# A change to a kernel

A Trainium2 kernel in raw Bass. Each change is traced through the code before it is run; then its result is given, and at the end why.

## The inputs

From the reference program:

~~~python
D_MODEL = 1024
BATCH = 1
SEQ = 256
DEPTH = 1
CONV_A_WIDTH = 512
CONV_A_K = 3
DN_HEADS = 8
DN_DK = 128
DN_DV = 128
DN_CONV_K = 5
CHUNK = 64
DN_QK = DN_HEADS * DN_DK
DN_VW = DN_HEADS * DN_DV
N_BRANCH = 2
D_FF = 2816
N_MOD = 9
EPS = 1e-6
SPLIT_SIZES = (
    CONV_A_WIDTH,
    CONV_A_WIDTH,
    CONV_A_WIDTH,
    2 * DN_QK + DN_VW,
    DN_VW,
    4 * DN_HEADS,
    N_BRANCH * D_MODEL,
)
IN_COLS = sum(SPLIT_SIZES)
SPLIT_OFFSETS = tuple(int(v) for v in np.cumsum(SPLIT_SIZES)[:-1])
DEPTH_2 = 2
N_MIXERS = 2
N_ATTN_LAYERS = (DEPTH_2 + 1) // 2
N_MLSTM_LAYERS = DEPTH_2 // 2
DA_HEADS = 8
DA_HEAD_DIM = 64
DA_V_DIM = 2 * DA_HEAD_DIM
DA_PROJ = 3 * DA_HEADS * 2 * DA_HEAD_DIM
Q_BLOCK = 128
REL_BUCKETS = 32
REL_MAX_DIST = 128
ML_HEADS = 4
ML_V_DIM = D_MODEL // ML_HEADS
ML_QK_DIM = ML_V_DIM // 2
ML_CHUNK = 64
CONV_WIDTH = 4
ML_QK_WIDTH = 2 * ML_HEADS * ML_QK_DIM
ML_V_WIDTH = ML_HEADS * ML_V_DIM
D_FF_2 = 4 * D_MODEL
_drawn_inputs = setup_inputs
def setup_inputs(seed=0):
    out = dict(first_inputs(seed))
    for name, value in second_inputs(seed + 1).items():
        if name != "x":
            out[name + "_2"] = value
    return out
def setup_inputs(seed=0):
    import zlib
    import numpy as np
    out = dict(_drawn_inputs(seed))
    spreads = {}
    factors = {'norm_ffn1': 4.169,
     'dn_norm': 8.0,
     'norm_ffn2': 7.014,
     'attn_lambda_q1_2': 8.0,
     'mlstm_norm_2': 2.844,
     'mlstm_b_i_2': 64.0,
     'mlstm_conv_b_2': 33.446,
     'mlstm_head_norm_2': 3.848}
    for name, (base, spread) in spreads.items():
        noise = np.random.default_rng([zlib.crc32(name.encode()), seed]).standard_normal(out[name].shape)
        drawn = base * np.exp(spread * noise) if base else spread * noise
        out[name] = __import__('jax').numpy.asarray(drawn.astype(out[name].dtype))
    for name, factor in factors.items():
        out[name] = (out[name] * factor).astype(out[name].dtype)
    return out
~~~

## The kernel

This version passes the check below. Parts that the changes do not touch are left out, as marked.

~~~python
from contextlib import ExitStack
import concourse.bass as bass
import numpy as np
from concourse import mybir
F32 = mybir.dt.float32
F32R = mybir.dt.float32r
ALU = mybir.AluOpType
ACT = mybir.ActivationFunctionType
AX = mybir.AxisListType
P = 128
S = 256
D = 1024
KD = D // P
# ... lines 14 to 19 left out
CH = 64
# ... lines 21 to 26 left out
ML_H = 4
SLAB = 256
SLOTS = 4
HALVES = 4
# ... lines 31 to 37 left out
def constants():
    r = np.arange(P)
    half, loc = r // CH, r % CH
# ... lines 41 to 78 left out
    after = np.where(k[None, :] >= q[:, None], 0.0, NEG)
# ... lines 80 to 88 left out
class Chain:
    def __init__(self, engine, sem):
        self.engine, self.sem, self.n = engine, sem, 0
    def link(self, instruction):
        instruction.then_inc(self.sem, 1)
        self.n += 1
        self.engine.wait_ge(self.sem, self.n)
class Follow:
    def __init__(self, engine, sem):
        self.engine, self.sem, self.n = engine, sem, {}
    def next(self, name, steps=1):
        self.n[name] = self.n.get(name, 0) + steps
        self.engine.wait_ge(self.sem(name), self.n[name])
class Plan:
    def __init__(self):
        self.slab, self.slabs, self.loads, self.sums, self.key = {}, [], [], {}, []
        self.uses, self.due = [0, 0, 0, 0], []
        self.shared, self.seen = {}, {0: 0, 1: 0, 10: 0}
    def weight(self, key, w, k0, nk, col, wide=False):
        self.slab[key] = len(self.slabs)
# ... lines 109 to 114 left out
        if key[0] in ("ada", "mod") and key[1] in APART:
            b = 5 if key[0] == "ada" else 6
            at = b - 4
        elif key in (("m0d", 0), ("m1d", 0)):
# ... lines 119 to 121 left out
        elif key[0] in PAIRED:
# ... lines 123 to 144 left out
    def bank(self, *key):
        return self.sums[key]
def make_plan(A):
    plan = Plan()
# ... lines 149 to 155 left out
    plan.ada(1, False, halves=(0,))
    plan.due = [("ada", 3)]
# ... lines 158 to 193 left out
    for kind, key in FIRST + FILL:
# ... lines 195 to 228 left out
    for kind, j in MSLABS:
# ... lines 230 to 238 left out
MSLABS = ([("mqk", 0), ("mqk", 2), ("mvo", 0), ("mqk", 1), ("mvo", 1), ("mqk", 3)]
          + [("mvo", j) for j in range(2, 8)])
# ... lines 241 to 247 left out
def with_ada(items, pairs):
    out = []
    for i, item in enumerate(items):
# ... lines 251 to 266 left out
def build(nc, A, out):
# ... lines 268 to 271 left out
    plan = make_plan(A)
# ... lines 273 to 276 left out
    with ctx:
# ... lines 278 to 280 left out
        w_hi = [at(f"w_hi{i}", [P, 4, SLAB], F32R, (32 + 4 * i) * KB) for i in range(HALVES)]
        w_lo = [at(f"w_lo{i}", [P, 4, SLAB], F32R, (48 + 4 * i) * KB) for i in range(HALVES)]
        hT = at("hT", [P, KD, S], F32, 64 * KB)
        u_hl = at("u_hl", [P, KD, 2, S], F32R, 72 * KB)
        u_hi, u_lo = u_hl[:, :, 0, :], u_hl[:, :, 1, :]
# ... lines 286 to 290 left out
        def sm(name, shape, dt=F32):
            nonlocal o
            x = at(name, shape, dt, o)
            o += (4 * int(np.prod(shape[1:])) + 31) // 32 * 32
            return x
        prm = sm("prm", [P, 3 * P])
        modc = sm("modc", [P, NMOD * KD])
        cact = sm("cact", [P, KD])
        cpad = sm("cpad", [P, KD, 32])
        gcol = sm("gcol", [P, 4 * KD])
        wg2g = sm("wg2g", [P, KD, 2 * ML_H])
        cc = sm("cc", [P, 4])
# ... lines 303 to 308 stand in the diff
        lamv = sm("lamv", [P, 4, 64])
        lam = sm("lam", [P, 8])
        stat = sm("stat", [P, 48])
        bif = sm("bif", [4, 2])
        wg2 = sm("wg2", [P, KD, 2 * ML_H])
        wba = sm("wba", [P, KD, 4 * HD])
        act_mark = sm("act_mark", [P, 1])
        big = (o + 31) // 32 * 32
        def cs(name):
            a, n = C_at[name]
            return cst[:, a:a + n]
# ... lines 320 to 327 left out
        sq2 = [at(f"sq2_{i}", [P, 2, S], F32, big + x * KB) for i, x in enumerate((70, 72, 74, 64))]
# ... lines 329 to 372 left out
        aT = [at(f"aT{i}", [P, 384], F32, big + x * KB) for i, x in enumerate((55, 80, 82, 84, 70, 71.5, 73, 74.5))]
# ... lines 374 to 382 left out
        vo = at("vo", [P, 16, S], F32, big + 8 * KB)
        vt3 = at("vt3", [P, 2, 8, P], F32, big + 24 * KB)
# ... lines 385 to 387 left out
        acol = at("acol", [P, 2, 2 * ML_H], F32, big + 50 * KB)
        ss2 = at("ss2", [P, 2 * ML_H], F32, big + 51 * KB)
        den2 = at("den2", [P, 2 * ML_H], F32, big + 51 * KB + 64)
        dsq2 = at("dsq2", [P, 2 * ML_H], F32, big + 51 * KB + 128)
# ... lines 392 to 402 left out
        def bank(i):
            return ps[i][:, :]
        def two_heads(b, part):
            return bank(b)[:, part * S:(part + 1) * S].rearrange("q (h c) -> q h c", h=2)
        def two(b):
            return bank(b).rearrange("p (k t) -> p k t", k=2)
        SEM = {}
        def s(name):
            if name not in SEM:
                SEM[name] = ctx.enter_context(nc.semaphore(name))
            return SEM[name]
        raw_loaded = [s(f"raw_loaded{r}") for r in range(SLOTS)]
        bank_free = {b: s(f"bank_free{b}") for b in (0, 1, 3, 5, 6, 10, 13)}
        halves_done = s("halves_done")
# ... lines 417 to 439 left out
        def kparts(nk):
            return (range(0, min(4, nk)), range(4, nk))
# ... lines 442 to 445 left out
        def raw_half(n, h):
# ... lines 447 to 450 left out
            ks = kparts(nk)[h]
# ... lines 452 to 456 left out
        def low_ready(n, h):
            if h:
                return s("lo_ready1"), sum(raw_half(m, 1)[1] for m in range(n + 1))
            if by_pool(n):
                return s("lo_ready_pool"), by_gpsimd.index(n) + 1
            return s("lo_ready0"), by_vector.index(n) + 1
# ... lines 463 to 474 left out
        LATE = NORMS[3:]
        MID = {"f1": 0, "f2": 11, "m0": 22, "m1": 38}
        @block.sync
        def _(sp):
            def load(i):
                kind, n = plan.loads[i]
                r = i % SLOTS
                if i >= SLOTS:
# ... lines 483 to 489 left out
                    else:
                        for h in range(2):
                            sem, count = low_ready(m, h)
                            sp.wait_ge(sem, count)
# ... lines 494 to 505 left out
            for i in range(len(plan.loads)):
# ... lines 507 to 514 left out
                if 17 <= i < 21:
                    j, n = i - 17, ("a_log_fwd", "a_log_bwd", "dt_bias_fwd", "dt_bias_bwd")[i - 17]
                    sp.dma_start(abc[:, j, :], A[n].broadcast_to([P, HD])).then_inc(s("abc_in"), 16)
                if 21 <= i < 25:
                    j, n = i - 21, ("q1", "q2", "k1", "k2")[i - 21]
                    sp.dma_start(lamv[:, j, :], A[f"attn_lambda_{n}_2"].broadcast_to([P, 64])).then_inc(s("small_in"), 16)
# ... lines 521 to 536 left out
        def _(pool):
            pool.memset(cpad, 0.0).then_inc(s("cpad_zero"), 1)
            for n in range(LAST + 1):
                for h in ((0, 1) if by_pool(n) else (1,)):
                    src, k = raw_half(n, h)
                    half = (2 * n + h) % HALVES
                    pool.wait_ge(hi_ready, 2 * n + h + 1)
                    for kt in range(k):
                        pool.tensor_tensor(w_lo[half][:, kt, :], src[:, kt, :], w_hi[half][:, kt, :].bitcast(F32),
                                           ALU.subtract).then_inc(low_ready(n, h)[0], 1)
                if plan.key[n][0] == "aqkv" and 4 <= AQKV.index(plan.key[n][1]) < 8:
# ... lines 548 to 553 left out
                    for k in (2 * c, 2 * c + 1):
                        pool.wait_ge(s("first_gain"), k + 1)
                        pool.tensor_tensor(hT[:, k, :], hT[:, k, :], rstd, ALU.mult).then_inc(s("first_h"), 1)
        @block.tensor
        def _(pe):
            def open_bank(*key):
                b, before = plan.bank(*key)
                if before:
                    pe.wait_ge(bank_free[b], before)
                for other, n in plan.shared.get(key, ()):
                    pe.wait_ge(bank_free[other], n)
                return b
            def ada_sums(p, halves=(0, 1)):
                b = open_bank("ada", p) if 0 in halves else plan.bank("ada", p)[0]
                for a in halves:
                    r = arrived(pe, ("ada", 2 * p + a))
                    for k in range(4):
                        mm = pe.matmul(bank(b)[32 * k:32 * k + 32, :], cpad[:, 4 * a + k, :], raw4[r][:, k, :],
                                       start=(a == 0), stop=(a == 1), skip_group_check=True)
                    mm.then_inc(s("ada_sums"), 1)
            def mod_sums(p):
                if p in BY_VECTOR:
                    pe.wait_ge(s("row_sums"), 2 * BY_VECTOR.index(p) + 2)
                else:
                    b, before = plan.bank("ada", p)
                    pe.wait_ge(bank_free[b], before + 1)
                b = open_bank("mod", p)
                for q in range(4):
                    x = row_at(p)[:, q * P:(q + 1) * P]
                    if p in BY_VECTOR:
                        mm = pe.matmul(bank(b)[:, q:q + 1], x, cs("ones")[:, 0:1], start=True, stop=True, skip_group_check=True)
# ... lines 585 to 590 stand in the diff
                sem, count = low_ready(n, h)
                ks = range(0, 4) if wide else kparts(nk)[h]
                if h == 0:
                    pe.wait_ge(sem, count)
                by_tile = ready and ready[2] == 1
                for m, kt in [(m, kt) for kt in ks for m in range(2)] if by_tile else [(m, kt) for m in range(2) for kt in ks]:
                    if m == 0 and kt in between:
                        between[kt]()
                    if m == 0 and h:
                        pe.wait_ge(sem, count - (ks.stop - 1 - kt))
                    if m == 0 and ready and kt % ready[2] == 0:
                        pe.wait_ge(ready[0], ready[1] + (k0 + kt) // ready[2] + 1)
                    x, y = (w[i][:, kt - ks.start, m * P:(m + 1) * P] for w in (w_hi, w_lo))
                    z = hl(k0 + kt)
                    if b >= 10:
                        o = bank(b - 10 + m)
                        pe.matmul(two(b - 10 + m), x, z, start=(first and kt == ks.start), stop=False,
                                  skip_group_check=True)
                        mm = pe.matmul(o[:, 0:S], y, z[:, 0, :], start=False, stop=(last and kt == ks.stop - 1),
                                       skip_group_check=True)
                        continue
                    for q, (a, c) in enumerate(((x, 0), (x, 1), (y, 0))):
                        mm = pe.matmul(bank(b)[:, m * S:(m + 1) * S], a, z[c] if type(z) is tuple else z[:, c, :],
                                       start=(first and m == 0 and kt == ks.start and q == 0),
                                       stop=(last and kt == ks.stop - 1 and q == 2), skip_group_check=True)
                mm.then_inc(halves_done, 1)
            U, MIDS = (lambda k: u_hl[:, k]), (lambda k: mid_hl[:, :, k])
            MH = lambda k: (m_hl[0][:, k, :], m_hl[1][:, k, :])
            def slab(key, group, hl, q=0, nq=1, ready=None):
                n = plan.slab[key]
                b = open_bank(*group) if q == 0 else plan.bank(*group)[0]
                half(n, 0, b, hl, q == 0, False, ready)
                half(n, 1, b, hl, False, q == nq - 1, ready)
            def u_ready(norm):
                return s("u_ready"), 8 * SPLIT.index(norm), 1
            def first_slab(ready):
# ... lines 627 to 629 left out
                half(n, 0, b, U, True, False, ready, between)
                warm(1)
                half(n, 1, b, U, False, True, ready)
            def warm(n):
                for _ in range(n):
                    pe.matmul(bank(7), cs("ident"), cst[:, 0:512], start=True, stop=True, skip_group_check=True)
            def squares(norm, tiles=(0, 1, 6, 7)):
# ... lines 637 to 639 left out
                for k in (0, 1) if norm in LATE[:-1] else tiles:
                    if k == 6:
                        pe.wait_ge(s("sq_ready"), 4 * v + 4)
                    last = k == (1 if norm in LATE[:-1] else 7)
                    if norm == "final2":
                        for t in range(2):
                            mm = pe.matmul(bank(2)[:, t:t + 1], uf[:, k, t * P:(t + 1) * P], cs("ones")[:, 0:1],
                                           start=(k == 0 and t == 0), stop=last, skip_group_check=True)
                        continue
                    mm = pe.matmul(bank(2)[:, 0:S], cs("ones"), uf[:, k, :], start=(k == 0), stop=last,
                                   skip_group_check=True)
                    if norm == "attn":
                        mm = pe.matmul(bank(2)[:, S:2 * S], cs("ones"), sq2[0][:, k, :], start=False, stop=last,
                                       skip_group_check=True)
                if 6 in tiles:
                    mm.then_inc(s("ss_ready"), 1)
            def ffn(name, norm, then):
                ups, downs, mods = ADA[name]
                ready = u_ready(norm)
                for i in range(11):
                    for t in range(2):
                        if (name, i, t) == ("f1", 0, 0):
                            first_slab(ready)
                        else:
                            slab((name, i, t), (name, i, t), U, ready=ready if i == 0 else None)
# ... lines 665 to 756 left out
            def mixer():
# ... lines 758 to 771 left out
                for b, key in ((5, ("ada", 13)), (6, ("mod", 13))):
                    pe.wait_ge(bank_free[b], plan.bank(*key)[1] + 1)
# ... lines 774 to 927 left out
            def attention():
                def evicted(j):
                    b, before = plan.bank("aqkv", j)
                    pe.wait_ge(bank_free[b], before + 1)
# ... lines 932 to 941 left out
                def values(g):
                    evicted(8 + g)
                    if g:
                        pe.wait_ge(s("a_v"), g)
                    for t in range(2):
                        for i in range(2):
                            mm = pe.transpose(bank(4)[:, (2 * t + i) * P:(2 * t + i + 1) * P],
                                              qa[:, 16 + 2 * g + i, t * P:(t + 1) * P], cs("ident"))
                    mm.then_inc(s("a_vT"), 1)
# ... lines 951 to 967 left out
                def out_turned(part):
                    pe.wait_ge(s("a_on"), part + 1)
                    for h in range(4):
                        for t in range(2):
                            mm = pe.transpose(bank(OUT_BANKS[part][h // 2])[:, (h % 2) * S + t * P:(h % 2) * S + (t + 1) * P],
                                              otm[:, t, 4 * part + h, :], cs("ident"))
                        if h % 2:
                            mm.then_inc(s("a_oT"), 1)
                def after(t):
# ... lines 977 to 998 left out
                    elif t == 18:
                        values(0)
# ... lines 1001 to 1004 left out
                    elif t == 20:
                        values(1)
# ... lines 1007 to 1011 left out
                    elif t == 22:
                        values(2)
                        out_turned(0)
                    elif t == 23:
                        product(4)
                        product(5)
                        values(3)
# ... lines 1019 to 1023 left out
                for i, j in enumerate(AQKV):
                    b = open_bank("aqkv", j)
                    for h in range(2):
                        half(plan.slab[("aqkv", j)], h, b, U, h == 0, h == 1, u_ready("attn") if i == 0 else None)
# ... lines 1028 to 1030 left out
                for part in range(2):
                    for c in range(4):
                        b = open_bank("ao", part, c // 2, c % 2)
                        half(plan.slab[("ao", part, c // 2)], c % 2, b, lambda k: a_hl[k // 4][:, k % 4], True, True,
                             (s("a_ready"), 0, 2))
                        if part == 0:
                            after(24 + c)
            def mlstm():
                def gates():
                    pe.wait_ge(s("wg_ready"), 1)
                    for kt in range(KD):
                        for g in range(2):
# ... lines 1043 to 1058 stand in the diff
                        for i, r in enumerate((4, 7)):
                            o = 384 + 8 * t + 4 * i
                            mm = pe.transpose(bank(3)[:, o:o + 4], rows2[0:4, r, t * P:(t + 1) * P], cs("ident")[0:4, 0:4])
                    mm.then_inc(s("m_acol"), 1)
                def rows(g):
                    pe.wait_ge(s("m_acol_in"), 1)
# ... lines 1065 to 1074 left out
                        pe.wait_ge(s("m_sc"), h - 1)
                        pe.wait_ge(s("m_r2"), 1)
                    pe.matmul(score[:, 0:S], qk2[:, 4 + h, 0:P], qk2[:, h, :], start=True, stop=True)
                    pe.matmul(score[:, S:S + P], qk2[:, 4 + h, P:S], qk2[:, h, P:S], start=True, stop=True)\
                        .then_inc(s("m_s"), 1)
# ... lines 1080 to 1086 stand in the diff
                    v = [vt3[:, t, 2 * h:2 * h + 2, :].rearrange("p m c -> p (m c)") for t in range(2)]
                    for out_c, v_c in ((lambda t: num[:, t * S:(t + 1) * S], v),
                                       (lambda t: den[:, 400 + t:401 + t], [cs("ones")[:, 0:1]] * 2)):
                        pe.matmul(out_c(0), x[:, 0:P], v_c[0], start=True, stop=True)
                        pe.matmul(out_c(1), x[:, P:S], v_c[0], start=True, stop=False)
                        mm = pe.matmul(out_c(1), x[:, S:S + P], v_c[1], start=False, stop=True)
                    mm.then_inc(s("m_num"), 1)
                def turned(h):
                    pe.wait_ge(s("m_y"), h + 1)
                    if h == 0:
                        pe.wait_ge(s("m_v"), ML_H)
                    elif h == 1:
                        pe.wait_ge(s("m_d"), ML_H)
                    else:
                        pe.wait_ge(s("m_sc"), h + 1)
                    for m in range(2):
                        for t in range(2):
                            mm = pe.transpose(bank(MT[h])[:, m * S + t * P:m * S + (t + 1) * P],
                                              ytm[h % 2][:, t, m * P:(m + 1) * P], cs("ident"))
                    mm.then_inc(s("m_T"), 1)
                def after(t):
# ... lines 1108 to 1115 stand in the diff
                        rows(0)
# ... lines 1117 to 1136 stand in the diff
                        turned(0)
                        product(3)
                    elif t == 20:
                        turned(1)
                    elif t == 22:
                        turned(2)
                    elif t == 23:
                        turned(3)
# ... lines 1145 to 1151 stand in the diff
            warm(1)
            mixer()
            warm(3)
            ffn("f2", "ffn2", "attn")
            attention()
            mlp("m0", "mlp0", "mlstm")
            mlstm()
# ... lines 1159 to 1162 left out
        def _(act):
            chain = Chain(act, s("act_order"))
            link = chain.link
            def split_hi(n, h):
# ... lines 1167 to 1171 left out
                if t >= HALVES:
                    act.wait_ge(halves_done, t - HALVES + 1)
                src, k = raw_half(n, h)
                act.copy(w_hi[t % HALVES][:, 0:k, :], src).then_inc(hi_ready, 1)
# ... lines 1176 to 1178 left out
            def filled(key):
                act.wait_ge(halves_done, 2 * plan.slab[key] + 2)
            def low_out(key):
                b, before = plan.bank(*key)
                filled(key)
                for m in range(2):
                    op = act.copy(lowp[b != 10][:, m, :], two(b - 10 + m)[:, 1, :])
                op.then_inc(s(f"low_out{b}"), 1)
            def row_out(p):
# ... lines 1188 to 1191 left out
                act.copy(row_at(p), bank(b)).then_inc(bank_free[b], 1)
# ... lines 1193 to 1207 left out
            def shifted(name):
                first = 8 * SPLIT.index(name)
                shift = {"ffn1": 0, "mix": 3, "ffn2": 6}[name]
                for k in range(KD):
# ... lines 1212 to 1214 left out
                    if name == "ffn1" and k % 4 == 0:
                        b, before = plan.bank("mod", k // 4)
                        act.wait_ge(bank_free[b], before + 1)
# ... lines 1218 to 1220 left out
            def fresh(name, key, c):
                b, before = plan.bank(*key)
                act.wait_ge(bank_free[b], before + 1)
# ... lines 1224 to 1236 left out
            def ffn(name, norm_name, then):
# ... lines 1238 to 1243 left out
                def mid(i):
                    act.wait_ge(s("mid_f"), MID[name] + i + 1)
                    act.copy(mid_hi[:, 2 * i:2 * i + 2, :], mt).then_inc(s("mid_hi_ready"), 1)
                for i in range(11):
# ... lines 1248 to 1255 left out
                    act.wait_ge(bank_free[ba], before_a + 1)
# ... lines 1257 to 1269 left out
            def evict(key, dst, f=None):
                b, _ = plan.bank(*key)
                filled(key)
                op = act.copy(dst, two(b)) if f is None else act.activation(dst, two(b), f)
                op.then_inc(bank_free[b], 1)
# ... lines 1275 to 1320 left out
            def take(kind, key, after):
                if kind == "qkv":
# ... lines 1323 to 1327 left out
                    b, _ = plan.bank(kind, key)
# ... lines 1329 to 1333 left out
                    op.then_inc(bank_free[b], 1)
                elif kind == "c":
                    evict((kind, key), yaf[:, 2 * key:2 * key + 2, :])
                elif kind == "b":
                    b, before = plan.bank(kind, key)
                    act.wait_ge(bank_free[b], before + 1)
                    sl = slice(2 * key, 2 * key + 2)
                    act.copy(ya_hl[:, sl, 0, :], yaf[:, sl, :]).then_inc(s("ya_hi_ready"), 1)
# ... lines 1342 to 1379 left out
            def mixer():
# ... lines 1381 to 1384 left out
                for i in range(HEADSTART):
                    next(pieces)
                    if i == 0:
                        act.wait_ge(s("u_ready"), 8 * SPLIT.index("mix") + 8)
# ... lines 1389 to 1393 left out
                    if i == 9:
                        act.wait_ge(s("brow_out"), 16)
                        act.dma_start(bias_dram, bias_row.broadcast_to([P, 8 * 384])).then_inc(s("bias_copies"), 16)
# ... lines 1397 to 1410 left out
                    if i == 7:
                        act.wait_ge(s("g_ps"), 1)
                        act.copy(tk(TGS), bank(4)[:, 0:32]).then_inc(s("gs_ready"), 1)
# ... lines 1414 to 1441 left out
            def heads_hi(c):
                act.copy(u_hi[:, 4 * c:4 * c + 4, :], qkv[:, 4 * c:4 * c + 4, :]).then_inc(s("yb_hi_ready"), 1)
            def delta(hh, fill):
# ... lines 1445 to 1462 left out
                for j in range(2):
                    follow.next("d_pa")
                    act.copy(flat(amat[:, 2 * j:2 * j + 2]), bank(4 + j)).then_inc(s("d_ap"), 1)
# ... lines 1466 to 1470 left out
                for level in range(5):
                    for j in range(2):
                        follow.next("d_pa")
                        act.copy(flat(tmat[:, 2 * j:2 * j + 2]), bank(4 + j)).then_inc(s("d_ap"), 1)
# ... lines 1475 to 1510 left out
            def mlp(name, norm_name, then):
                first = MID[name]
                def mid(j):
                    act.wait_ge(s("mid_f"), first + j + 1)
                    act.copy(mid_hi[:, 2 * j:2 * j + 2, :], (mt, mt2)[j % 2]).then_inc(s("mid_hi_ready"), 1)
# ... lines 1516 to 1528 left out
            def attention():
# ... lines 1530 to 1539 left out
                def values(g):
                    act.wait_ge(s("a_vT"), g + 1)
                    act.copy(vt2[:, :, 2 * g:2 * g + 2, :], bank(4).rearrange("p (t h c) -> p t h c", t=2, h=2))\
                        .then_inc(s("a_v"), 1)
                def turned(h):
                    act.wait_ge(s("a_T"), h + 1)
                    act.copy(aT[h], bank(6)[:, 0:384]).then_inc(s("a_aT"), 1)
# ... lines 1547 to 1560 left out
                def high(part):
                    for b in range(2):
                        act.wait_ge(s("a_oT"), 2 * part + b + 1)
                        act.activation(a_hl[part][:, 2 * b:2 * b + 2, 0, :], two(OUT_BANKS[part][b]), ACT.Copy, scale=lam[:, 6:7])\
# ... lines 1565 to 1598 left out
                values(0)
# ... lines 1600 to 1605 left out
                values(1)
# ... lines 1607 to 1612 left out
                values(2)
# ... lines 1614 to 1616 left out
                values(3)
# ... lines 1618 to 1629 left out
            def mlstm():
                def silu2(e):
                    m = MSILU[e]
                    act.wait_ge(s("m_conv"), e + 1)
                    for k in range(2):
                        t = 2 * m + k
# ... lines 1636 to 1645 stand in the diff
                    act.activation(x[:, 0:S], x[:, 0:S], ACT.Exp, bias=acol[:, 0, h:h + 1])
                    act.activation(x[:, S:S + P], x[:, S:S + P], ACT.Exp, bias=acol[:, 1, h:h + 1])\
                        .then_inc(s("m_e"), 1)
                def sums(h):
                    act.wait_ge(s("m_num"), h + 1)
                    if h:
                        act.wait_ge(s("m_ss"), h)
                    for t in range(2):
                        op = act.activation(nsq[:, t, :], two(5 + h % 2)[:, t, :], ACT.Square,
# ... lines 1655 to 1660 left out
                def gate(h):
                    b, before = plan.bank("mvo", 4 + h)
                    act.wait_ge(bank_free[b], before + 1)
                    x = vo[:, 8 + 2 * h:10 + 2 * h, :]
                    act.activation(x, x, ACT.Sigmoid).then_inc(s("m_o"), 1)
                def high(h):
                    act.wait_ge(s("m_uf"), h + 1)
                    act.copy(m_hl[0][:, 2 * h:2 * h + 2, :], uf[:, 2 * h:2 * h + 2, :]).then_inc(s("m_uhi"), 1)
                first = plan.slab[MSLABS[0]]
                ahead(first)
                ahead(first + 1)
                norm("mlstm")
                silu2(0)
                ahead(first + 2)
                act.wait_ge(s("m_x"), 1)
                link(act.activation(rows2[:, 2, :], rows2[:, 2, :], ACT.Exp, scale=-1.0))
# ... lines 1677 to 1683 stand in the diff
                silu2(2)
                ahead(first + 5)
# ... lines 1686 to 1692 stand in the diff
                silu2(3)
# ... lines 1694 to 1704 stand in the diff
                sums(3)
                roots(1)
                gate(0)
                gate(1)
                ahead(first + 11)
# ... lines 1710 to 1720 left out
            mlp("m0", "mlp0", "mlstm")
            mlstm()
# ... lines 1723 to 1726 left out
            for t in range(2):
                act.wait_ge(s("y_T"), t + 1)
                act.activation(y_tm[:, 1, 512 * t:512 * t + 512], bank(4 + 2 * t), ACT.Copy, scale=rstd[:, 1:2])\
                    .then_inc(s(f"y_ready{t}"), 1)
        @block.vector
        def _(dve):
# ... lines 1733 to 1739 left out
            def ahead(n):
# ... lines 1741 to 1743 left out
                half = (2 * n + 2) % HALVES
                dve.wait_ge(hi_ready, 2 * n + 3)
                dve.tensor_tensor(w_lo[half][:, 0:k, :], src, w_hi[half][:, 0:k, :].bitcast(F32), sub)\
                    .then_inc(low_ready(n + 1, 0)[0], 1)
            def filled(key):
                dve.wait_ge(halves_done, 2 * plan.slab[key] + 2)
            def mod_out(p):
# ... lines 1751 to 1756 left out
                dve.tensor_tensor(m, x, prm[:, B_ADA + 4 * p:B_ADA + 4 * p + 4], add).then_inc(bank_free[b], 1)
                dve.wait_ge(bank_free[b], before + 1)
# ... lines 1759 to 1799 left out
            def low(name, c):
# ... lines 1801 to 1804 left out
                op.then_inc(s("u_ready"), 2)
            def scaled(g, k):
                dve.scalar_tensor_tensor(uf[:, k, :], hT[:, k, :], g[:, k:k + 1], rstd, mul, mul).then_inc(s("uf_ready"), 1)
            def shifted_low(name, k):
                dve.wait_ge(s("u_hi_ready"), 8 * SPLIT.index(name) + k + 1)
                dve.scalar_tensor_tensor(u_lo[:, k, :], uf[:, k, :], mod_at(MODS[name])[:, k:k + 1],
                                         u_hi[:, k, :].bitcast(F32), add, sub).then_inc(s("u_ready"), 1)
# ... lines 1812 to 1826 left out
            def total(key, dst):
# ... lines 1828 to 1831 left out
                op.then_inc(bank_free[b], 1)
                dve.wait_ge(bank_free[b], before + 1)
            def residual(key, c, then, gate=None, factor=None):
# ... lines 1835 to 1853 left out
                op.then_inc(bank_free[b], 1)
                dve.wait_ge(bank_free[b], before + 1)
# ... lines 1856 to 1930 left out
            def take(kind, key, low):
# ... lines 1932 to 1937 left out
                if kind == "qkv":
                    hh, j = key
                    n = 6 * hh + j
                    dve.wait_ge(bank_free[b], before + 1)
# ... lines 1942 to 1944 left out
                elif kind == "v":
                    bc, before_c = plan.bank("c", key)
                    dve.wait_ge(bank_free[bc], before_c + 1)
                    filled((kind, key))
                    sl = slice(2 * key, 2 * key + 2)
                    dve.tensor_tensor(cv[:, sl, 1:1 + S], yaf[:, sl, :], two(b), mul).then_inc(bank_free[b], 1)
                    dve.wait_ge(bank_free[b], before + 1)
                elif kind == "b":
                    filled((kind, key))
                    y = yaf[:, 2 * key:2 * key + 2, :]
                    dve.tensor_tensor(y, y, two(b), mul).then_inc(bank_free[b], 1)
                    return key
                return None
            def ya_out(j, h):
                b, before = plan.bank("ga", 2 * j + h)
                dve.wait_ge(bank_free[b], before + 1)
                b, before = plan.bank("ya", j, h)
                dve.wait_ge(halves_done, 2 * plan.slab[("ya", j)] + h + 1)
                y = yao[j][:, 2 * h:2 * h + 2, :]
                dve.tensor_tensor(y, y, two(b), mul).then_inc(bank_free[b], 1)
# ... lines 1965 to 2030 left out
            def mixer():
# ... lines 2032 to 2070 left out
                for j in range(4):
# ... lines 2072 to 2075 left out
                    dve.tensor_tensor(mt, gb[j // 2][:, sl, :], two(b), mul).then_inc(bank_free[b], 1)
                    dve.wait_ge(bank_free[b], before + 1)
# ... lines 2078 to 2088 left out
            def gates():
# ... lines 2090 to 2099 left out
                for src, dst in ((TG, TGN), (TB, TBN)):
                    for side, rows in enumerate(SIDES):
# ... lines 2102 to 2105 left out
                        last = dve.tensor_copy(y[:, 3, :], x[:, 0, 1 - side, :])
                last.then_inc(s("g_ready"), 1)
# ... lines 2108 to 2132 left out
            def delta(hh, fill):
# ... lines 2134 to 2160 left out
                dve.tensor_tensor(flat(bmat), over(cs("identc"), 4 * HG), flat(tmpc), sub).then_inc(s("d_dp"), 1)
# ... lines 2162 to 2199 left out
                for n in range(4):
# ... lines 2201 to 2215 left out
                    else:
                        follow.next("d_pd")
                        for g in range(2):
                            hs2 = slice(2 * g, 2 * g + 2)
                            dve.tensor_tensor(vns[:, hs2], two_heads(4 + g, 0),
                                              t4(TB)[:, n, hs2, None].broadcast_to([P, 2, P]), mul).then_inc(s("d_dp"), 1)
# ... lines 2222 to 2261 left out
                for j in (2 * hh, 2 * hh + 1):
                    b, before = plan.bank("z", j)
                    dve.wait_ge(bank_free[b], before + 1)
# ... lines 2265 to 2314 left out
            def evict(key, dst, r):
                b, _ = plan.bank(*key)
                filled(key)
                return dve.tensor_tensor(dst, two(b), r[:, None, :].broadcast_to([P, 2, S]), mul).then_inc(bank_free[b], 1)
            def attention():
# ... lines 2320 to 2340 left out
                def combine(h):
# ... lines 2342 to 2349 left out
                    for blk, (o, n) in enumerate(((256, 128), (0, 256))):
                        op = dve.scalar_tensor_tensor(a[:, o:o + n], x[:, 1, o:o + n], r[:, 2 + blk:3 + blk], x[:, 0, o:o + n], mul, add)
                    op.then_inc(s("a_comb"), 1)
                def normed(part):
# ... lines 2354 to 2356 left out
                    for t in range(2):
                        x = otm[:, t, 4 * part:4 * part + 4, :]
                        op = dve.tensor_tensor(x, x, r[:, t, :, None].broadcast_to([P, 4, P]), mul)
                    op.then_inc(s("a_on"), 1)
                def lows(part):
                    for b in range(2):
                        dve.wait_ge(s("a_uhi"), 2 * part + b + 1)
                        x = a_hl[part][:, 2 * b:2 * b + 2]
                        dve.scalar_tensor_tensor(x[:, :, 1, :], two(OUT_BANKS[part][b]), lam[:, 6:7], x[:, :, 0, :].bitcast(F32), mul, sub)\
# ... lines 2366 to 2373 left out
                dve.reciprocal(rstd, rms).then_inc(s("first_rstd"), 1)
# ... lines 2375 to 2402 left out
                g2 = prm[:, NRM["mlstm"]:NRM["mlstm"] + KD]
                dve.tensor_tensor(wg2g, wg2, g2[:, :, None].broadcast_to([P, KD, 2 * ML_H]), mul)\
                    .then_inc(s("wg_ready"), 1)
                lows(0)
                def added(part, c, then):
                    dve.wait_ge(halves_done, 2 * plan.slab[("ao", part, c // 2)] + c % 2 + 1)
# ... lines 2409 to 2425 left out
                        summed("mlp0", c - 1)
            def mlstm():
                IG, X, T, LF, AR, CM, NCM, EM, ONE = range(9)
                row = lambda k: rows2[0:4, k, :]
                def take(i):
# ... lines 2431 to 2436 stand in the diff
                    b, before = plan.bank("mqk", MSILU[e])
                    dve.wait_ge(bank_free[b], before + 1)
                    if e >= 2:
                        dve.wait_ge(s("m_qk"), e - 1)
                    for t in range(4):
# ... lines 2442 to 2449 left out
                def logits():
                    dve.wait_ge(s("m_gates"), 1)
                    dve.tensor_tensor(row(IG), bank(3)[0:4, 0:S], rstd[0:4, :], mul)
                    link(dve.tensor_tensor(row(X), bank(3)[32:36, 0:S], rstd[32:36, :], mul))
# ... lines 2454 to 2468 left out
                    dve.tensor_tensor(x[:, 0:S], rowp, cs2("after"), add)
                    dve.tensor_tensor(x[:, S:S + P], rowp[:, P:S], cs2("after")[:, 0:P], add).then_inc(s("m_d"), 1)
# ... lines 2471 to 2491 left out
                def normed(g):
# ... lines 2493 to 2495 left out
                    for h in (2 * g, 2 * g + 1):
                        if h >= 2:
                            dve.wait_ge(s("m_T"), h - 1)
                        dve.tensor_tensor(ytm[h % 2], two(5 + h % 2),
                                          root2[:, 2 * h:2 * h + 2, None].broadcast_to([P, 2, S]), mul).then_inc(s("m_y"), 1)
                def gated(h):
                    dve.wait_ge(s("m_T"), h + 1)
                    dve.wait_ge(s("m_o"), h + 1)
                    for m in range(2):
                        k = 2 * h + m
                        op = dve.scalar_tensor_tensor(uf[:, k, :], two(MT[h])[:, m, :], prm[:, HEAD_NORM + k:HEAD_NORM + k + 1],
                                                      vo[:, 8 + k, :], mul, mul)
# ... lines 2508 to 2516 left out
                first = plan.slab[MSLABS[0]]
                ahead(first)
                summed("mlstm", 3)
# ... lines 2520 to 2578 left out
            dve.reciprocal(rstd[:, 0:2], rms[:, 0:2]).then_inc(s("r_ready"), 1)
# ... lines 2580 to 2603 left out
~~~

## The check

Each version is built for the chip and then run in the instruction-level simulator with its race detector on. The run must end, and the outputs must be finite and agree with the reference within bounds. A version can fail by a data race, a semaphore race, a deadlock, NaN or inf, wrong values, a read of memory that it has not written, or a refusal by the build. The simulator fills memory that was never written with NaN and refuses most reads of bytes that still belong to an earlier tile.

## Change 1, to the kernel above

~~~diff
--- before.py
+++ after.py
@@ -303,6 +303,7 @@
         abc = sm("abc", [P, 4, HD])
         rms = sm("rms", [P, S])
         rstd = sm("rstd", [P, S])
+        rcol = sm("rcol", [P, 2])
         sil = sm("sil", [P, 2, S])
         mt = sm("mt", [P, 2, S])
         relt = sm("relt", [P, 8])
@@ -585,6 +586,21 @@
                     else:
                         mm = pe.transpose(bank(b)[:, q * P:(q + 1) * P], x, cs("ident"))
                 mm.then_inc(s("mod_sums"), 1)
+            def token_half(n, h, b, first, last):
+                i = (2 * n + h) % HALVES
+                sem, count = low_ready(n, h)
+                ks = kparts(plan.slabs[n][2])[h]
+                if h == 0:
+                    pe.wait_ge(sem, count)
+                for t, kt in [(t, kt) for t in range(2) for kt in ks]:
+                    if t == 0 and h:
+                        pe.wait_ge(sem, count - (ks.stop - 1 - kt))
+                    x, y = (w[i][:, kt - ks.start, :] for w in (w_hi, w_lo))
+                    for q, (c, z) in enumerate(((0, x), (0, y), (1, x))):
+                        mm = pe.matmul(bank(b)[:, t * S:(t + 1) * S], u_hl[:, kt, c, t * P:(t + 1) * P], z,
+                                       start=(first and t == 0 and kt == ks.start and q == 0),
+                                       stop=(last and kt == ks.stop - 1 and q == 2), skip_group_check=True)
+                mm.then_inc(halves_done, 1)
             def half(n, h, b, hl, first, last, ready=None, between={}):
                 w, k0, nk, col, wide = plan.slabs[n]
                 i = (2 * n + h) % HALVES
@@ -1043,16 +1059,15 @@
                             mm = pe.matmul(bank(3)[32 * g:32 * g + 4, 0:S], wg2g[:, kt, 4 * g:4 * g + 4], hT[:, kt, :],
                                            start=(kt == 0), stop=(kt == KD - 1))
                     mm.then_inc(s("m_gates"), 1)
-                def values(h):
-                    b, before = plan.bank("mvo", h)
+                def evicted(key):
+                    b, before = plan.bank(*key)
                     pe.wait_ge(bank_free[b], before + 1)
-                    if h:
-                        pe.wait_ge(s("m_v"), h)
+                def factor_column():
+                    evicted(MSLABS[0])
                     for t in range(2):
-                        for i in range(2):
-                            mm = pe.transpose(bank(7)[:, (2 * t + i) * P:(2 * t + i + 1) * P],
-                                              vo[:, 2 * h + i, t * P:(t + 1) * P], cs("ident"))
-                    mm.then_inc(s("m_vT"), 1)
+                        mm = pe.matmul(bank(7)[:, t:t + 1], rstd[:, t * P:(t + 1) * P], cs("ident")[:, 0:1],
+                                       start=True, stop=True)
+                    mm.then_inc(s("m_col"), 1)
                 def cols():
                     pe.wait_ge(s("m_m"), 1)
                     for t in range(2):
@@ -1080,7 +1095,7 @@
                 def product(h):
                     num, den = bank(5 + h % 2), bank(4 - h % 2)
                     pe.wait_ge(s("m_sc"), h + 1)
-                    pe.wait_ge(s("m_v"), h + 1)
+                    evicted(("mvo", h))
                     if h >= 2:
                         pe.wait_ge(s("m_y"), h - 1)
                     x = sct[h % 2]
@@ -1108,8 +1123,8 @@
                     if t == 1:
                         squares("mlstm")
                         gates()
-                    elif t == 7:
-                        values(0)
+                    elif t == 4:
+                        factor_column()
                     elif t == 8:
                         cols()
                     elif t == 9:
@@ -1117,20 +1132,15 @@
                         scores(0)
                     elif t == 10:
                         scores(1)
-                    elif t == 11:
-                        values(1)
                     elif t == 12:
                         product(0)
                     elif t == 13:
                         product(1)
                     elif t == 15:
-                        values(2)
                         rows(1)
                         scores(2)
                     elif t == 16:
                         scores(3)
-                    elif t == 17:
-                        values(3)
                     elif t == 18:
                         product(2)
                     elif t == 19:
@@ -1145,7 +1155,10 @@
                 for i, key in enumerate(MSLABS):
                     b = open_bank(*key)
                     for h in range(2):
-                        half(plan.slab[key], h, b, U, h == 0, h == 1, u_ready("mlstm") if i == 0 else None)
+                        if key[0] == "mvo" and key[1] < 4:
+                            token_half(plan.slab[key], h, b, h == 0, h == 1)
+                        else:
+                            half(plan.slab[key], h, b, U, h == 0, h == 1, u_ready("mlstm") if i == 0 else None)
                         after(2 * i + h)
                 columns("mo", 4, lambda k: MH(k), (s("m_ready"), 0, 2), then="mlp1")
             ffn("f1", "ffn1", "mix")
@@ -1636,10 +1649,6 @@
                         op = act.activation(qk2[:, t, :], cac2[e % 2][:, k, :], ACT.Silu,
                                             bias=prm[:, CONV2_B + t:CONV2_B + t + 1])
                     op.then_inc(s("m_qk"), 1)
-                def values(h):
-                    act.wait_ge(s("m_vT"), h + 1)
-                    act.copy(vt3[:, :, 2 * h:2 * h + 2, :], bank(7).rearrange("p (t m c) -> p t m c", t=2, m=2))\
-                        .then_inc(s("m_v"), 1)
                 def exps(h):
                     act.wait_ge(s("m_d"), h + 1)
                     x = ex2[h % 2]
@@ -1677,7 +1686,6 @@
                 act.activation(rows2[:, 2, :], rows2[:, 2, :], ACT.Ln, bias=cc[0:4, 2:3]).then_inc(s("m_ln"), 1)
                 ahead(first + 3)
                 silu2(1)
-                values(0)
                 ahead(first + 4)
                 act.wait_ge(s("m_acol"), 1)
                 act.copy(acol, bank(3)[:, 384:400].rearrange("p (t h) -> p t h", t=2)).then_inc(s("m_acol_in"), 1)
@@ -1686,7 +1694,6 @@
                 exps(0)
                 act.wait_ge(s("m_acol_in"), 1)
                 act.activation(acol[:, :, 4:8], acol[:, :, 4:8], ACT.Exp, scale=-1.0).then_inc(s("m_em"), 1)
-                values(1)
                 exps(1)
                 ahead(first + 6)
                 sums(0)
@@ -1694,11 +1701,9 @@
                 sums(1)
                 ahead(first + 7)
                 roots(0)
-                values(2)
                 ahead(first + 8)
                 exps(2)
                 exps(3)
-                values(3)
                 ahead(first + 9)
                 sums(2)
                 ahead(first + 10)
@@ -2431,6 +2436,14 @@
                     kind, j = MSLABS[i]
                     if kind == "mqk":
                         evict((kind, j), pad2[MSILU.index(j) % 2][:, :, 3:3 + S], rstd)
+                    elif j < 4:
+                        if j == 0:
+                            dve.wait_ge(s("m_col"), 1)
+                            link(dve.tensor_copy(rcol, bank(7)[:, 0:2]))
+                        b, _ = plan.bank(kind, j)
+                        filled((kind, j))
+                        dve.tensor_tensor(vt3[:, :, 2 * j:2 * j + 2, :].rearrange("p t m c -> p t (m c)"), two(b),
+                                          rcol[:, :, None].broadcast_to([P, 2, S]), mul).then_inc(bank_free[b], 1)
                     else:
                         evict((kind, j), vo[:, 2 * j:2 * j + 2, :], rstd)
                 def conv2(e):
~~~

### Trace

1. The diff, hunk by hunk.
- SBUF: `rcol`, [P, 2] F32, padded to 32 bytes, placed after `rstd`.
- PE: new `token_half`, which uses `w_hi`, `w_lo`, `u_hl`, `bank(b)`, the low-ready semaphores and `halves_done`.
- PE in `mlstm`: `values` goes, and with it the transposes of `vo` into bank 7, the wait on `m_v` and the increment of `m_vT`. `evicted` and `factor_column` come in; the latter writes bank 7 columns 0 and 1 and increments `m_col`.
- PE `product`: the wait on `m_v` becomes `evicted(("mvo", h))`.
- PE `after`: `values(0..3)` at t = 7, 11, 15, 17 go, and `factor_column()` comes at t = 4.
- PE slab loop: mvo 0..3 go through `token_half`.
- ACT: the definition of `values` and its four calls go, with the waits on `m_vT`, the reads of bank 7, the writes of `vt3` and the increments of `m_v`.
- DVE `take`: for mvo j < 4 it copies `rcol` out of bank 7 once, then writes `vt3` from the bank, scaled by `rcol`, and increments `bank_free[b]`.

2. Are the sums of `token_half` right? For n = mvo 0, h = 0, `kparts(8)` gives ks = 0..3, and `w[i][:, kt - 0, :]` is [128, 256]. The stationary operand is `u_hl[:, kt, c, t*P:(t+1)*P]`, [128, 128]. The output is 128 tokens by 256 columns at `bank(b)[:, t*256:(t+1)*256]`, so t = 0 and t = 1 fill one 2 KiB bank. For h = 1, ks = 4..7, the weight index is 0..3 and the `u_hl` index 4..7. The three terms are u_hi·w_hi, u_hi·w_lo and u_lo·w_hi, the same three as in `half`. Both operands are F32R. The product is u-transposed times w, the token-major form of the value.

3. Do the flags accumulate correctly? `start` is true only at t = 0, kt = 0, q = 0 of half 0. The Trainium skill's PSUM page says such a matmul clears the written bits of the whole bank over its quadrants. The first write at t = 1 therefore overwrites, later ones add, and half 1 passes first = False. Each element gets 8 · 3 = 24 contributions. Sound.

4. Are weights and u in place? At h = 0 the wait is `pe.wait_ge(sem, count)`. At h = 1, t = 0 the wait is `count - (7 - kt)`: count - 3 at kt = 4, count at kt = 7. All pieces are present before t = 1 starts. The low part is computed from the high part, so the high part is there too. `u_ready` is waited on in slab 0 (mqk 0), and mvo 0 is slab 2 on the same queue, after all eight tiles were required. `halves_done` rises once per half, on the last matmul, as in `half`, so the counts used by `filled` stay 2n + 2.

5. `factor_column` at t = 4, after half 0 of mvo 0. `evicted(MSLABS[0])` waits until DVE has evicted mqk 0. That eviction multiplies by `rstd`, so `rstd` is written by then. The matmul takes `rstd[:, t*P:(t+1)*P]` as stationary and `ident[:, 0:1]` as moving, giving out[m] = rstd[0, tP + m]. `rstd` comes from a product with an all-ones matrix, so row 0 holds the full factor. The second `start` clears bits, not data, so column 0 survives. Both operands are F32 in SBUF.

6. Does DVE read `rcol` safely? `dve.wait_ge(s("m_col"), 1)` is followed by `link(dve.tensor_copy(rcol, bank(7)[:, 0:2]))`, and `link` waits for that copy's completion before the next instruction. For j = 1..3 it is already written. One PSUM tensor input per instruction is legal: `two(b)` is PSUM and `rcol` is SBUF. Could this circle back? PE at t = 4 needs only take(0), which precedes take(2) on DVE, and that needs slab 0 done. No cycle here.

7. Layout of `vt3`: it is [P, 2, 8, P], and the slice `2j:2j+2` regrouped to [P, 2, 256] has contiguous inner runs. `two(b)` is [P, 2, 256] with dimension 1 equal to t. `product` reads `vt3[:, t, 2h:2h+2, :]` as [P, 256], which matches. Its new wait on `bank_free[b]` at before + 1 follows the DVE write, whose completion raises that count. Earlier owners of the `vt3` bytes lie on lines left out; nothing printed puts a conflict there.

8. Space: 32 bytes of growth is small, and the full map is left out.

9. Now the waits tied to the removed block. The removed increment is ACT's `.then_inc(s("m_v"), 1)` in `values(h)`, issued four times. Its readers before the change were `pe.wait_ge(s("m_v"), h)` in PE `values`, `pe.wait_ge(s("m_v"), h + 1)` in `product`, and one more in `turned`:
`if h == 0: pe.wait_ge(s("m_v"), ML_H)`.
The first two go. Does the third go as well? The hunk at old line 1080 covers 1080 to 1086, and the next begins at 1108. `turned` lies between them, after the `product` body and before `def after(t)`, so no hunk touches it. With ML_H = 4 it demands m_v ≥ 4.

10. Does anything else raise `m_v`? In the printed code only ACT `values` did, once per head, which gives exactly the 4 that `turned(0)` asked for. The new DVE branch increments `bank_free[b]`, not `m_v`. Lines left out are lines the change leaves alone. An extra increment there would have let PE's old `values(h)` overwrite bank 7 before ACT had read it, so none is to be expected.

11. When is it met? `after(t)` keeps `turned(0)` at the step before `product(3)`, t = 19. PE gets there with m_v = 0 and needs 4. It issues nothing further: the transposes, `m_T`, slab halves beyond that point and the output never come. DVE's `gated(0)` waits for `m_T` ≥ 1, so it cannot complete either. Every schedule meets this.

12. Weighing: arithmetic, layout, the new column and the new evictions are consistent in the printed lines. Possible conflicts over bytes on hidden lines are only possible, whereas the orphaned wait in `turned(0)` is certain. The forecast is a hang of PE on `m_v`.

Verdict before the run: it deadlocks (chance of passing: 3 in 100).

### Result

The version deadlocked.

~~~text
DeadlockException: Deadlock detected!
simulate(): machine quiescent with 32 timeline(s) still parked — deadlock:
  core 0 I-11831: parked on SemWait { wait: SyncWait { sync_type: semaphore, id: 186, ant_name: Some("m_v"), wait_mode: sem_ge_imm, wait_value: Some(4), wait_reg: None }, receive_overhead_ns: 29 }
  core 0 I-15595: parked on SemWait { wait: SyncWait { sync_type: semaphore, id: 182, ant_name: Some("m_num"), wait_mode: sem_ge_imm, wait_value: Some(4), wait_reg: None }, receive_overhead_ns: 4 }
  core 0 I-1732: parked on SemWait { wait: SyncWait { sync_type: semaphore, id: 112, ant_name: Some("hi_ready"), wait_mode: sem_ge_imm, wait_value: Some(338), wait_reg: None }, receive_overhead_ns: 35 }
[cut]
~~~

## Trying a fix

Steps 9 to 11 found it: the wait parked on `m_v` with value 4 is `turned(0)`, which nothing now signals. The wait on `m_num` with value 4 is ACT in `sums(3)`, behind the unissued `product(3)`. The message is cut after `hi_ready` 338.

~~~diff
--- before.py
+++ after.py
@@ -1110,5 +1110,5 @@
                     pe.wait_ge(s("m_y"), h + 1)
                     if h == 0:
-                        pe.wait_ge(s("m_v"), ML_H)
+                        evicted(("mvo", ML_H - 1))
                     elif h == 1:
                         pe.wait_ge(s("m_d"), ML_H)
~~~

PE now waits for DVE's eviction of value slab 3, which follows the copy of `rcol` out of bank 7, likely the bank that `turned(0)` overwrites. `product(3)`, next at t = 19, needs the same count, and the old wait needed that eviction too, so no new circle arises. No space or count changes. What remains is a fault that the deadlock hid, such as an unseen reader of `m_v` or a conflict over `vt3` bytes on left-out lines; neither looks likely. Chance of passing: 84 in 100.

The patched version passed the check.

The run confirms that the orphaned wait was the only fault the check meets; the patched version was not run on a chip. The patch cures the hang but, if bank 7 is the bank that `turned(0)` overwrites, its wait is not needed for that: `product(0)` already waits for `("mvo", 0)`, which DVE evicts after copying `rcol` out of bank 7. That it is bank 7 stays a guess, since the values of `MT` are on left-out lines.

## Why change 1 failed

The deciding rule comes from the code and the message: a wait needs its increments. The Trainium skill's page on debugging hangs lists unsatisfiable semaphore waits as a cause, so a chip would hang too; not run.

In the passing kernel ACT's four increments satisfied the wait. They also showed that ACT had finished reading bank 7 before PE went on to `turned(0)`.

The trace in hindsight. The forecast was right. Step 9 decided it by finding the third reader of `m_v` in unchanged `turned`; steps 10 and 11 followed it to the park. Step 10 rested partly on inference about left-out lines ("so none is to be expected"). Its reason was too strong: an extra increment after PE's last wait on `m_v` would have let nothing be overwritten. The message settles the doubt: `m_v` never reached 4. Step 5's account of `rstd`, and step 7's and step 8's view of byte placement, also touched left-out lines. The patched version keeps the same `token_half`, `factor_column` and `vt3` code, so those doubts are settled for the simulator only. The trace named no second fault, and the run showed none.

To carry over. When a change removes the block that increments a semaphore, list every wait on that semaphore, including those in functions that no hunk touches. For a wait that is then dropped or replaced, check what buffer or bank it protected and which remaining wait covers that.
